# Hybrid transformer layer: attention, gated linear recurrence, gated merge, per-layer embedding

A Trainium2 kernel in Tile, and a series of changes to it. Each change is traced through the code, then its result is given.

The kernel projects 512 normalised tokens, runs four head pairs of softmax attention and four recurrent heads, merges both through sigmoid gates, and applies an output projection and a gated embedding. Each fp32 operand of the dense projections is split into a high and a low float32r part, and three matmuls per 128-deep slice accumulate in a PSUM bank. PE keeps the order in which the code traces its instructions; the other engines are mostly free to reorder ready work. The generators in `sides` (`recurrence`, `hgrn_rest`, `qk_norm`, `attention` and a few more) are interleaved with the dense projections by the model clock `now`, which `tick` advances by 0.681 per dense slice and `cost` by the price of side matmuls. Tagged pools hand out SBUF and PSUM slots, and NoSync edges made by `held` keep some instructions behind a dense matmul.

## The inputs

The reference program's inputs, by name, type and shape:

~~~text
x: float32 [1, 512, 1024]
p: float32 [1, 1, 512, 256]
norm_gain: float32 [1, 1024]
w_in: float32 [1, 1024, 6144]
q_norm_gain: float32 [1, 64]
k_norm_gain: float32 [1, 64]
rel_bias: float32 [32, 8]
hgrn_lb_logits: float32 [1, 512]
hgrn_out_gain: float32 [1, 512]
w_up_a: float32 [1, 512, 1024]
w_up_b: float32 [1, 512, 1024]
w_out: float32 [1, 1024, 1024]
w_ple: float32 [1, 256, 1024]
w_ple_gate: float32 [1, 1024, 1024]
~~~

## The kernel

This version passes the check below.

~~~python
import math
from contextlib import ExitStack
import numpy as np
import concourse.bass as bass
import concourse.tile as tile
from concourse import mybir
from concourse._compat import with_exitstack
from concourse.masks import make_identity
F32 = mybir.dt.float32
R = mybir.dt.float32r
I32 = mybir.dt.int32
AF = mybir.ActivationFunctionType
OP = mybir.AluOpType
AX = mybir.AxisListType
S = 512
D = 1024
KD = D // 128
NT = S // 128
HEADS = 8
HPAIRS = 4
GH = 4
PLE = 256
EPS = 1e-6
NEG = -1e30
LEVELS = (16, 8, 4, 2, 1)
STEPS = ((0, 1, 2), (3,))
PACE = (21.0, 21.0)
HP = 2.5
H0 = 8.0
HOP = 10.0
BESIDE = 30.0
LD = 2
LATE = 3
EARLY = (2, 3, 4, 5)
WARM = 9
XN = (0.6,) * 7 + (2.0, 0.6)
ORDER = [("bg", 0), ("ag", 0), ("bf", 1), ("bg", 1), ("ag", 1), ("gb", 0), ("bf", 2), ("gb", 1), ("gb", 2), ("bg", 2), ("ag", 2),
         ("gb", 3), ("bf", 3), ("gb", 4), ("gb", 5), ("bg", 3), ("ag", 3), ("ga", 0), ("ga", 1), ("gb", 6), ("gb", 7),
         ("ga", 4), ("ga", 2), ("ga", 3), ("ga", 5), ("ga", 6), ("ga", 7)] + [("ub", i) for i in range(KD)]
AHEAD = 150
FAR = 10
ENG = {mybir.EngineType.PE}
FIRST = {mybir.EngineType.Activation, mybir.EngineType.DVE, mybir.EngineType.SP}
NSMALL = 18
@with_exitstack
def hybrid_layer_kernel(
    ctx: ExitStack,
    tc: tile.TileContext,
    xT: bass.AP,
    xhead: bass.AP,
    pT: bass.AP,
    smalls: bass.AP,
    ed: bass.AP,
    masks: bass.AP,
    w_tok: bass.AP,
    w_tr: bass.AP,
    w_up: bass.AP,
    w_o: bass.AP,
    w_g: bass.AP,
    w_p: bass.AP,
    out: bass.AP,
):
    nc = tc.nc
    V, A, G, PE = nc.vector, nc.scalar, nc.gpsimd, nc.tensor
    cst = ctx.enter_context(tc.tile_pool(name="cst", bufs=1))
    sb = ctx.enter_context(tc.tile_pool(name="sb", bufs=1))
    psum = ctx.enter_context(tc.tile_pool(name="psum", bufs=1, space=bass.MemoryType.PSUM))
    ctx.enter_context(tc.manual_schedule(engines=ENG))
    scratch = ctx.enter_context(tc.tile_pool(name="scratch", bufs=2, space=bass.MemoryType.DRAM))
    BUFS = {"w": 2, "wh": 3, "wl": 3, "A": 16, "X": 16, "YB": 8, "H": 12, "T": 3, "Q": 4, "KT": 2, "SG": 4, "VV": 4, "s32": 1, "st": 1, "N": 1, "ps": 8}
    def unit(tag, name, dt=F32, shape=(128, 512)):
        return sb.tile(list(shape), dt, tag=tag, bufs=BUFS[tag], name=name)
    def bank(tag, name):
        return psum.tile([128, 512], F32, tag=tag, bufs={"mm": 3, "g": 2, "a": 3}[tag], name=name)
    now = [0.0]
    sides = []
    done = set()
    def spawn(gen, after=0.0):
        sides.append([now[0] + after, gen])
    def run_due():
        again = True
        while again:
            again = False
            for s_ in list(sides):
                w = s_[0]
                if callable(w):
                    if not w():
                        continue
                elif w > now[0]:
                    continue
                again = True
                try:
                    y = next(s_[1])
                    s_[0] = y if callable(y) else now[0] + y
                except StopIteration:
                    sides.remove(s_)
    def tick(us):
        now[0] += us
        run_due()
    def cost(us):
        now[0] += us
    def in_order(inst):
        tc.stamp_issue_order_token(inst.ins, "side")
    dense = []
    def held(inst):
        tc.add_manual_dep(inst.ins, dense[-1].ins.name,
                          mybir.DependencyInfo(mybir.DependencyClass.NoSync, mybir.DependencyReason.SCHED_ONLY))
        return inst
    def held_from(us, insts, until=None):
        def later():
            for inst in insts if until not in done else []:
                held(inst)
            yield 0.0
        spawn(later(), us)
    def drain(name):
        while name not in done:
            tick(0.5)
    sm = cst.tile([128, NSMALL], F32, name="sm")
    mkf = cst.tile([128, 32 + 32 * len(LEVELS)], F32, name="mkf")
    xr = []
    def load_x(k0, k1):
        for k in range(k0, k1):
            t = unit("H", f"xr{k}")
            nc.sync.dma_start(t, xT[k])
            xr.append(t)
    pb = cst.tile([128, 9, 512], F32, name="pb")
    xfirst = pb[:, 0, 0:272]
    raw0 = unit("w", "wf0", shape=(128, 2, 512))
    A.preload_act_table_set("natural_log_exp_and_others")
    with tc.high_priority():
        nc.scalar.dma_start(sm, smalls)
    warm = bank("g", "warm")
    one = nc.const_aps.tensor(1.0, (128, 128), F32)
    for i in range(WARM):
        PE.matmul(warm[:, 0:128], one, one, start=True, stop=True)
    epsc = cst.tile([128, 1], F32, name="epsc")
    V.memset(epsc, EPS)
    onec = cst.tile([128, 1], F32, name="onec")
    V.memset(onec, 1.0)
    ident = cst.tile([128, 128], F32, name="ident")
    make_identity(nc, ident)
    sc = cst.tile([128, NT, 128], F32, name="sc")
    G.memset(sc, 0.0)
    gain = sm[:, 0:8]
    kgain = sm[:, 9:10]
    ogain = sm[:, 10:14]
    lbl = sm[:, 14:18]
    eye = mkf[:, 0:32]
    mk = mkf[:, 32:].bitcast(I32).rearrange("p (l t) -> p l t", l=len(LEVELS))
    qgain = cst.tile([128, 1], F32, name="qgain")
    lb = cst.tile([128, 6, GH], F32, name="lb")
    lbv, ln1mlb = lb[:, 3], lb[:, 5]
    def lower_bound():
        V.tensor_scalar(qgain, sm[:, 8:9], 0.125, None, op0=OP.mult)
        V.tensor_copy(lb[:, 0], lbl)
        V.tensor_sub(lb[:, 1], lbl, lb[:, 0])
        A.activation(lb[:, 1], lb[:, 1], AF.Exp)
        V.reciprocal(lb[:, 2], lb[:, 1])
        V.tensor_mul(lb[:, 2], lb[:, 1], lb[:, 2])
        V.tensor_sub(lb[:, 3], lb[:, 2], lb[:, 2])
        V.tensor_scalar(lb[:, 4], lb[:, 3], -1.0, 1.0, op0=OP.mult, op1=OP.add)
        A.activation(lb[:, 5], lb[:, 4], AF.Ln)
    def split(hi, lo, src):
        A.activation(hi, src, AF.Copy)
        V.tensor_tensor(lo, src, hi.bitcast(F32), op=OP.subtract)
    def scale_split(hi, lo, src, g):
        A.activation(hi, src, AF.Copy, scale=g)
        V.scalar_tensor_tensor(lo, src, g, hi.bitcast(F32), op0=OP.mult, op1=OP.subtract)
    wseq, wraw, wtile, wpos = [], [], [], [0]
    late = []
    def w_sequence():
        wseq.extend((w_tok[g, kp], 2, 512) for g, kp in ((2, 0), (3, 0), (2, 1), (2, 2), (2, 3), (3, 1), (3, 2), (3, 3)))
        wseq.extend([(w_tr[0], KD, 128), (w_tr[4], KD, 128)])
        wseq.extend((w_tok[g, kp], 2, 512) for g in (0, 1) for kp in range(4))
        for kind, i in ORDER:
            if kind == "bf":
                wseq.extend([(w_tr[i], KD, 128), (w_tr[4 + i], KD, 128)])
            elif kind == "ub":
                wseq.append((w_up[i, 1], 4, 128))
            else:
                wseq.append((w_tr[{"bg": 12, "ag": 8, "ga": 16, "gb": 24}[kind] + i], KD, 128))
        for n in range(KD):
            wseq.append((w_up[n, 0], 4, 128))
        late.append(len(wseq))
        for n in range(KD):
            wseq.append((w_o[n], KD, 128))
        for n in range(KD):
            wseq.append((w_g[n], KD, 128))
    w_sequence()
    def w_load(upto):
        while len(wraw) <= min(upto, len(wseq) - 1):
            ap, kn, cols = wseq[len(wraw)]
            if len(wraw) >= late[0] or len(wraw) in EARLY:
                raw = unit("VV", f"wf{len(wraw)}", shape=(128, 2, 512)).rearrange("p a b -> p (a b)").rearrange(
                    "p (k c) -> p k c", k=kn)
            else:
                raw = unit("w", f"wf{len(wraw)}", shape=(128, kn, cols))
            (G if len(wraw) >= FAR else nc.sync).dma_start(raw, ap)
            wraw.append(raw)
    def w_split(upto):
        while len(wtile) <= min(upto, len(wseq) - 1):
            i = len(wtile)
            w_load(i)
            ap, kn, cols = wseq[i]
            hi = unit("wh", f"wh{i}", R, (128, kn, cols))
            lo = unit("wl", f"wl{i}", R, (128, kn, cols))
            split(hi, lo, wraw[i])
            wtile.append((hi, lo))
    def weight(ap, ahead=LD):
        i = wpos[0]
        wpos[0] += 1
        assert wseq[i][0] is ap or str(wseq[i][0]) == str(ap), i
        w_load(i + ahead + (LATE if i + ahead + LATE >= late[0] else 0))
        w_split(i + ahead)
        return wtile[i]
    def mm3(ps, wh, wl, xh, xl, kn, us=0.227):
        n, tot = 0, 3 * kn
        for k in range(kn):
            for a, b in ((wh, xh), (wh, xl), (wl, xh)):
                dense.append(PE.matmul(ps, a[:, k, :], b[k], start=(n == 0), stop=(n == tot - 1)))
                n += 1
            tick(3 * us)
    def sigmoid(dst, src):
        A.activation(dst, src, AF.Exp, scale=-1.0)
        A.activation(dst, dst, AF.Ln, bias=onec[:, 0:1])
        A.activation(dst, dst, AF.Exp, scale=-1.0)
    def rsqrt(y, t, ms):
        A.activation(t, ms, AF.Ln, bias=epsc[:ms.shape[0], 0:1])
        A.activation(y, t, AF.Exp, scale=-0.5)
        V.scalar_tensor_tensor(t, ms, EPS, y, op0=OP.add, op1=OP.mult)
        V.tensor_tensor(t, t, y, op=OP.mult)
        V.tensor_scalar(t, t, -0.5, 1.5, op0=OP.mult, op1=OP.add)
        V.tensor_tensor(y, y, t, op=OP.mult)
    def token_sums(sq, tmp, scale):
        V.transpose(tmp, sq)
        part = sb.tile([128, 16], F32, tag="n16", bufs=2, name="npart")
        V.tensor_reduce(part, tmp.rearrange("p (j c) -> p j c", c=32), axis=AX.X, op=OP.add)
        quad = sb.tile([32, 16, 4], F32, tag="n64", bufs=2, name="nquad")
        for i in range(4):
            A.activation(quad[:, :, i], part[32 * i:32 * i + 32], AF.Copy, scale=scale)
        ms = sb.tile([32, 16], F32, tag="n16", bufs=2, name="nms")
        V.tensor_reduce(ms, quad, axis=AX.X, op=OP.add)
        return ms
    def token_factor(ms):
        y = sb.tile([32, 16], F32, tag="n16b", bufs=2, name="ny")
        t = sb.tile([32, 16], F32, tag="n16b", bufs=2, name="nt")
        rsqrt(y, t, ms)
        return y
    def token_spread(dst, y):
        wide = sb.tile([128, 16], F32, tag="n16", bufs=2, name="nwide")
        for i in range(4):
            A.activation(wide[32 * i:32 * i + 32], y, AF.Copy)
        V.transpose(dst, wide[:, :, None].to_broadcast([128, 16, 32]))
    wraw.append(raw0)
    with tc.high_priority():
        nc.sync.dma_start(xfirst, xhead)
        for i in range(2):
            nc.sync.dma_start(raw0[:, 0, 256 * i:256 * i + 256], wseq[0][0][:, 0, 256 * i:256 * i + 256])
        x0 = unit("H", "xr0")
        xr.append(x0)
        nc.sync.dma_start(x0[:, 256:512], xT[0][:, 256:512])
        raw1 = unit("w", "wf1", shape=(128, 2, 512))
        wraw.append(raw1)
        nc.sync.dma_start(raw1[:, 0], wseq[1][0][:, 0])
        load_x(1, 2)
        nc.sync.dma_start(raw0[:, 1], wseq[0][0][:, 1])
        nc.sync.dma_start(raw1[:, 1], wseq[1][0][:, 1])
        load_x(2, 3)
    gh, gl, xh, xl = [], [], [], []
    rt = cst.tile([128, NT], F32, name="rt")
    def x_gain(k0, k1):
        for k in range(k0, k1):
            h_ = unit("A", f"gh{k}", R)
            l_ = unit("A", f"gl{k}", R)
            scale_split(h_, l_, xr[k], gain[:, k:k + 1])
            gh.append(h_)
            gl.append(l_)
    def w_halves(i):
        hi = unit("wh", f"wh{i}", R, (128, 2, 512))
        lo = unit("wl", f"wl{i}", R, (128, 2, 512))
        wtile.append((hi, lo))
        for kk in range(2):
            if i == 0 and kk == 0:
                c0, c1 = slice(0, 256), slice(256, 512)
                V.tensor_copy(hi[:, 0, c0], raw0[:, 0, c0])
                yield
                A.activation(hi[:, 0, c1], raw0[:, 0, c1], AF.Copy)
                for c in (c0, c1):
                    V.tensor_tensor(lo[:, 0, c], raw0[:, 0, c], hi[:, 0, c].bitcast(F32), op=OP.subtract)
                yield
                continue
            A.activation(hi[:, kk], wraw[i][:, kk], AF.Copy)
            V.tensor_tensor(lo[:, kk], wraw[i][:, kk], hi[:, kk].bitcast(F32), op=OP.subtract)
            yield
    ssum = unit("H", "ssum")
    rstd = unit("H", "rstd")
    def x_square(k):
        if k == 0:
            A.activation(ssum, xr[0], AF.Square)
            return
        t = unit("H", f"xsq{k}")
        A.activation(t, xr[k], AF.Square)
        V.tensor_tensor(ssum, ssum, t, op=OP.add)
    def x_normalise(rstd):
        def scaled(k):
            if k < KD:
                V.scalar_tensor_tensor(xr[k], xr[k], gain[:, k:k + 1], rstd, op0=OP.mult, op1=OP.mult)
        scaled(0)
        scaled(1)
        yield XN[0]
        for k in range(KD):
            h_ = unit("X", f"xh{k}", R)
            l_ = unit("X", f"xl{k}", R)
            split(h_, l_, xr[k])
            xh.append(h_)
            xl.append(l_)
            scaled(k + 2)
            yield XN[k + 1]
        done.add("x")
    def proj_tr(i, name):
        ws = weight(w_tr[i])
        ps = bank("mm", name)
        mm3(ps, ws[0], ws[1], xh, xl, KD)
        return ps
    def prod_tok(banks, xh, xl, w, k, kk, t):
        wh, wl = w
        s_ = slice(t * 128, t * 128 + 128)
        for i, (a, b) in enumerate(((xh[k], wh), (xl[k], wh), (xh[k], wl))):
            dense.append(PE.matmul(banks[t], a[:, s_], b[:, kk, :], start=(k == 0 and i == 0), stop=(k == KD - 1 and i == 2)))
        tick(0.681)
    def tok_pair(banks, xh, xl, ws, kp, one_by_one=False):
        w2 = [weight(w) for w in ws]
        if one_by_one:
            order = [(k2, kk, t) for k2 in range(2) for t in range(NT) for kk in range(2)]
        else:
            order = [(k2, kk, t) for h2 in (0, 2) for t in (h2, h2 + 1) for k2 in range(2) for kk in range(2)]
        for k2, kk, t in order:
            prod_tok(banks, xh, xl, w2[k2], 2 * (kp + k2) + kk, kk, t)
    def proj_tok(g, name, xh, xl):
        banks = [bank("mm" if t else "a", f"{name}{t}") for t in range(NT)]
        for kp in (0, 2):
            tok_pair(banks, xh, xl, [w_tok[g, kp], w_tok[g, kp + 1]], kp, kp == 0 and name == "ak")
        return banks
    def proj_values(xh, xl):
        bi = [bank("mm" if t < 3 else "a", f"bi{t}") for t in range(NT)]
        av = [bank("a" if t < 2 else "g", f"av{t}") for t in range(NT)]
        start(0)
        wb, wa = weight(w_tok[2, 0], 0), weight(w_tok[3, 0], 0)
        wh, wl = wb
        c0, c1 = slice(0, 256), slice(256, 512)
        for a, b, c in ((xh, wh, c0), (xl, wh, c0), (xh, wh, c1), (xl, wh, c1), (xh, wl, c0), (xh, wl, c1)):
            for t in range(2):
                PE.matmul(bi[t][:, c], a[0][:, t * 128:t * 128 + 128], b[:, 0, c],
                          start=(a is xh and b is wh and c == c0), stop=False)
        tick(1.44)
        for t in (2, 3):
            prod_tok(bi, xh, xl, wb, 0, 0, t)
        for banks, w, k in ((av, wa, 0), (bi, wb, 1), (av, wa, 1)):
            for t in range(NT):
                prod_tok(banks, xh, xl, w, k, k, t)
        for kp in range(1, 4):
            start(kp)
            w = weight(w_tok[2, kp], 0)
            for kk, t in [(kk, t) for t in range(NT) for kk in range(2)] if kp == 3 else \
                    [(kk, t) for kk in range(2) for t in range(NT)]:
                prod_tok(bi, xh, xl, w, 2 * kp + kk, kk, t)
        return bi, av
    def proj_av(av, xh, xl):
        w = weight(w_tok[3, 1])
        for kk in range(2):
            for t in range(NT):
                prod_tok(av, xh, xl, w, 2 + kk, kk, t)
        tok_pair(av, xh, xl, [w_tok[3, 2], w_tok[3, 3]], 2)
    def values(banks, name, scale=None):
        v = []
        for t in range(NT):
            if t % 2 == 0:
                pair = unit("VV", f"{name}v{t}", shape=(128, 2, 512))
            v.append(pair[:, t % 2])
            A.activation(v[t], banks[t], AF.Copy, scale=1.0 if scale is None else scale[:, t:t + 1])
        return v
    def silu_block(i, name):
        ps = proj_tr(i, name)
        t = unit("SG", name + "s")
        sigmoid(t, ps)
        V.tensor_tensor(t, t, ps, op=OP.mult)
        done.add(name)
        return t
    hg = {}
    hops = []
    runs = [1000]
    def beside_attention():
        seen, until = runs[0], now[0] + BESIDE
        if seen < 1000:
            yield lambda: runs[0] > seen or now[0] >= until
    def hgrn_gates(h, F, Q):
        a = unit("H", f"ha{h}")
        A.activation(a, F, AF.Abs)
        A.activation(a, a, AF.Exp, scale=-1.0)
        A.activation(a, a, AF.Ln, bias=onec[:, 0:1])
        um = unit("H", f"hu{h}")
        in_order(V.tensor_scalar(um, F, -1.0, 30.0, op0=OP.mult, op1=OP.min))
        A.activation(um, um, AF.Exp)
        A.activation(um, um, AF.Ln, bias=onec[:, 0:1], scale=lbv[:, h:h + 1])
        V.scalar_tensor_tensor(a, F, 0.0, a, op0=OP.min, op1=OP.subtract)
        kb = unit("H", f"hk{h}")
        V.tensor_tensor(kb, a, F, op=OP.subtract)
        A.activation(kb, kb, AF.Exp, bias=ln1mlb[:, h:h + 1])
        V.tensor_tensor(a, a, um, op=OP.add)
        cum = um
        for c in range(NT):
            s_ = slice(c * 128, c * 128 + 128)
            V.tensor_tensor_scan(cum[:, s_], onec.to_broadcast([128, 128]), a[:, s_], 0.0, OP.mult, OP.add)
        q = a
        sigmoid(q, Q)
        V.tensor_tensor(q, q, Q, op=OP.mult)
        hg[h] = (kb, q, cum)
    def hgrn_intra(h):
        kb, q, cum = hg[h]
        def kq(b):
            x = unit("Q", f"hx{h}_{b}")
            n = S // (2 * b)
            def v(t, half):
                return t.rearrange("p (n two b) -> p n two b", two=2, b=b)[:, :, half, :]
            ref = v(cum, 0)[:, :, b - 1:b].to_broadcast([128, n, b])
            if b > 1:
                in_order(V.tensor_tensor(v(x, 0), ref, v(cum, 0), op=OP.subtract))
                V.tensor_tensor(v(x, 1), v(cum, 1), ref, op=OP.subtract)
                A.activation(x, x, AF.Exp)
                V.tensor_tensor(v(x, 0), v(kb, 0), v(x, 0), op=OP.mult)
            else:
                in_order(V.tensor_tensor(v(x, 1), v(cum, 1), v(cum, 0), op=OP.subtract))
                A.activation(v(x, 1), v(x, 1), AF.Exp)
                A.activation(v(x, 0), v(kb, 0), AF.Copy)
            V.tensor_tensor(v(x, 1), v(q, 1), v(x, 1), op=OP.mult)
            return x
        def queries(t, b):
            return t.rearrange("p (n two b) -> p n two b", two=2, b=b)[:, :, 1, :]
        def diag(dst, l, r, b=None):
            for c in range(NT):
                for g in range(4):
                    o = c * 128 + 32 * g
                    d, m = dst[32 * g:32 * g + 32, c, :], r[:, o:o + 32]
                    if b:
                        d, m = queries(d, b), queries(m, b)
                    PE.matmul(d, l[:, o:o + 32], m, start=True, stop=True)
            cost(0.25 if b else 0.4)
        s32 = unit("s32", f"s32{h}", shape=(128, NT, 32))
        def pred(li, src):
            def half(t):
                return t.rearrange("p c (n two b) -> p c n two b", two=2, b=LEVELS[li])[:, :, :, 1, :]
            V.copy_predicated(half(s32), half(mk[:, li, None, :].to_broadcast([128, NT, 32])), half(src))
        k64 = kq(64)
        yield HP
        k32 = kq(32)
        yield HP
        k1 = kq(1)
        yield HP
        k16 = kq(16)
        yield HP
        yield from beside_attention()
        while hops:
            hops.pop()()
        lpb = bank("g", f"lpb{h}").rearrange("p (l c t) -> p l c t", l=4, c=NT)
        big = lpb[:, 2:4].rearrange("p l c t -> p (l c t)").rearrange("p (c t) -> p c t", c=NT)
        lpa = bank("g", f"lpa{h}").rearrange("p (l c t) -> p l c t", l=4, c=NT)
        for c in range(NT):
            for half in range(2):
                o, i = c * 128 + 32 * half, 64 * (c % 2) + 32 * half
                PE.matmul(big[i:i + 32, c // 2, :], k64[:, o:o + 32], k64[:, c * 128 + 64:c * 128 + 128],
                          start=True, stop=True)
        for c in range(NT):
            for half in range(2):
                o, i = c * 128 + 64 * half, 64 * (c % 2) + 32 * half
                PE.matmul(big[i:i + 32, 2 + c // 2, 0:32], k32[:, o:o + 32], k32[:, o + 32:o + 64], start=True, stop=True)
        cost(0.3)
        diag(lpb[:, 1], kb, q)
        diag(lpb[:, 0], k1, k1, 1)
        diag(lpa[:, 0], k16, k16, 16)
        V.tensor_tensor(s32, lpb[:, 1], eye[:, None, :].to_broadcast([128, NT, 32]), op=OP.mult)
        scv = sc.rearrange("p (i two) t -> p i two t", two=2)
        for par in range(2):
            i = 64 * par
            A.activation(scv[0:64, :, par, 64:128], big[i:i + 64, 0:2, :], AF.Copy)
            for half in range(2):
                j = 64 * half
                A.activation(scv[j:j + 32, :, par, j + 32:j + 64], big[i + 32 * half:i + 32 * half + 32, 2:4, 0:32], AF.Copy)
        pred(4, lpb[:, 0])
        yield HP
        nk = 3 * 128
        def turned_keys():
            kd = unit("KT", f"hkd{h}")
            cv = cum.rearrange("p (c t) -> p c t", c=NT)
            k3 = kd[:, :nk].rearrange("p (c t) -> p c t", c=3)
            V.tensor_tensor(k3, cv[:, 0:3, 127:128].to_broadcast([128, 3, 128]), cv[:, 0:3, :], op=OP.subtract)
            A.activation(kd[:, :nk], kd[:, :nk], AF.Exp)
            V.tensor_tensor(kd[:, :nk], kd[:, :nk], kb[:, :nk], op=OP.mult)
            kts = unit("KT", f"hkt{h}")
            V.transpose(kts[:, :nk].rearrange("p (b c k) -> p b c k", b=4, c=3),
                        kd[:, :nk].rearrange("p (c b k) -> p b c k", c=3, b=4))
            there = scratch.tile([128, 4, 96], F32, tag="turn", name=f"hkt{h}there")
            nc.sync.dma_start(there.rearrange("p b f -> p (b f)"), kts[:, :nk])
            for b in range(4):
                nc.sync.dma_start(kts[32 * b:32 * b + 32, :nk].rearrange("p (g f) -> p g f", g=4),
                                  there.rearrange("(g s) b f -> b s g f", g=4)[b])
            return kd, kts
        if h:
            kd, kts = turned_keys()
            yield HP
        ks = []
        for b in (8, 4, 2):
            ks.append(kq(b))
            yield HP
        if not h:
            kd, kts = turned_keys()
        yield 4.0 if h else 8.0
        A.activation(cum, cum, AF.Exp)
        V.tensor_tensor(q[:, 128:], q[:, 128:], cum[:, 128:], op=OP.mult)
        turned = A.activation(kd[:, :nk].rearrange("p (c g k) -> p g c k", c=3, g=4),
                              kts[:, :nk].rearrange("p (g c k) -> p g c k", g=4, c=3), AF.Copy)
        held(turned) if h == 0 else held_from(2.0, [turned], f"hds{h}")
        yield from beside_attention()
        for i, k_ in enumerate(ks):
            diag(lpa[:, 1 + i], k_, k_, LEVELS[1 + i])
        for i in range(4):
            pred(i, lpa[:, i])
        for g in range(4):
            s_ = slice(32 * g, 32 * g + 32)
            A.activation(sc[s_, :, s_], s32[s_], AF.Copy)
        hg[h] += (kd,)
    def hgrn_out(h, vb, sbg):
        kb, q, cum, kd = hg[h][:4]
        hv = slice(h * 128, h * 128 + 128)
        dsp = bank("g", f"hds{h}")
        done.add(f"hds{h}")
        for c in range(3):
            PE.matmul(dsp[:, c * 128:c * 128 + 128], kd[:, c * 128:c * 128 + 128], vb[c][:, hv],
                      start=True, stop=True)
        cost(0.65)
        st = unit("st", f"st{h}", shape=(128, 3, 128))
        V.tensor_copy(st[:, 0], dsp[:, 0:128])
        for c in (1, 2):
            e = c * 128 + 127
            V.scalar_tensor_tensor(st[:, c], st[:, c - 1], cum[:, e:e + 1], dsp[:, c * 128:c * 128 + 128],
                                   op0=OP.mult, op1=OP.add)
        op_ = []
        def products():
            op_.append(bank("mm", f"hop{h}"))
            for c in range(NT):
                s_ = slice(c * 128, c * 128 + 128)
                PE.matmul(op_[0][:, s_], vb[c][:, hv], sc[:, c, :], start=True, stop=(c == 0))
                if c:
                    PE.matmul(op_[0][:, s_], st[:, c - 1], q[:, s_], start=False, stop=True)
            cost(1.5)
        if h < GH - 1:
            hops.append(products)
            yield lambda: op_
        else:
            yield HOP
            products()
        op_ = op_[0]
        o = unit("YB", f"ho{h}")
        y = unit("N", f"hy{h}")
        A.activation(o, op_, AF.Square)
        gated = f"bg{h}" in done
        if gated:
            V.scalar_tensor_tensor(sbg[h], op_, ogain[:, h:h + 1], sbg[h], op0=OP.mult, op1=OP.mult)
        token_spread(y, token_factor(token_sums(o, y, 1.0 / 128)))
        if gated:
            V.tensor_tensor(sbg[h], sbg[h], y, op=OP.mult)
        else:
            V.scalar_tensor_tensor(o, op_, ogain[:, h:h + 1], y, op0=OP.mult, op1=OP.mult)
        hg[h] += (None if gated else o,)
    def hgrn_gated(h, sbg, res):
        yield lambda: f"bg{h}" in done and (h == 0 or f"yb{h - 1}" in done)
        sb_, o = sbg[h], hg[h][4]
        if o is not None:
            V.tensor_tensor(sb_, sb_, o, op=OP.mult)
        h_ = unit("YB", f"ybh{h}", R)
        l_ = unit("YB", f"ybl{h}", R)
        split(h_, l_, sb_)
        res.append((h_, l_))
        done.add(f"yb{h}")
    def hgrn_rest(h, vb, sbg, res):
        yield from hgrn_out(h, vb, sbg)
        yield from hgrn_gated(h, sbg, res)
    def recurrence(vb, sbg, res):
        for h in range(GH):
            yield lambda: h in hg
            if h == 0:
                yield H0
            yield from hgrn_intra(h)
            spawn(hgrn_rest(h, vb, sbg, res))
            yield HP
    def qk_norm(name, banks, g, res):
        hs = [unit("A", f"{name}h{i}", R) for i in range(HPAIRS)]
        ls = [unit("A", f"{name}l{i}", R) for i in range(HPAIRS)]
        raws = []
        ss = cst.tile([128, NT, HEADS], F32, name=name + "ss")
        y = cst.tile([128, NT, HEADS], F32, name=name + "y")
        t_ = cst.tile([128, NT, HEADS], F32, name=name + "t")
        for t in range(NT):
            raw = pb[:, (0 if name == "q" else 4) + t]
            with tc.high_priority(offset=AHEAD):
                A.activation(raw, banks[t], AF.Copy)
            sq = pb[:, ((8, 4, 5) if name == "q" else (8, 0, 1))[t % 3]]
            A.activation(sq, raw, AF.Square)
            V.tensor_reduce(ss[:, t], sq.rearrange("p (h d) -> p h d", h=HEADS), axis=AX.X, op=OP.add)
            raws.append(raw)
        V.tensor_scalar(ss, ss, 1.0 / 64, None, op0=OP.mult)
        rsqrt(y, t_, ss)
        for t in range(NT):
            r3 = raws[t].rearrange("p (h d) -> p h d", h=HEADS)
            V.tensor_tensor(r3, r3, y[:, t, :, None].to_broadcast([128, HEADS, 64]), op=OP.mult)
        yield 14.0
        for i in range(HPAIRS):
            tp = bank("a", f"{name}tp{i}")
            for t in range(NT):
                PE.transpose(tp[:, t * 128:t * 128 + 128], raws[t][:, i * 128:i * 128 + 128], ident)
            cost(0.44)
            with tc.high_priority(offset=AHEAD):
                scale_split(hs[i], ls[i], tp, g)
            res.append((hs[i], ls[i]))
            yield 1.3
        done.add(name)
    def attention(qn, kn, va, sags, res):
        def place(qb, j):
            return {0: (j, 0), 1: (2, 256 * j), 2: (j, 128), 3: (j, 0)}[qb]
        def tiles(step):
            return 2 + (len(STEPS[step]) > 1)
        Z0, PT0 = (3, 2), (6, 4)
        def scores(hp, step):
            (qh, ql), (kh, kl) = qn[hp], kn[hp]
            nt = tiles(step)
            sps = [bank("a", f"s{hp}{step}{i}") for i in range(nt)]
            extra = bank("mm", f"s{hp}{step}x") if nt > 2 else None
            def where(qb, j):
                b_, o = place(qb, j)
                return (extra, 0) if (qb, j) == (1, 1) else (sps[b_], o)
            for qb in STEPS[step]:
                nk = 128 * (qb + 1)
                for i in range(3):
                    for j in range(2):
                        js = slice(64 * j, 64 * j + 64)
                        b_, o = where(qb, j)
                        PE.matmul(b_[:, o:o + nk], (qh, ql, qh)[i][js, qb * 128:qb * 128 + 128], (kh, kh, kl)[i][js, :nk],
                                  start=(i == 0), stop=(i == 2))
            cost(sum(3 * max(0.107, (qb + 1) * 0.0538) for qb in STEPS[step]))
            return where
        def softmax(hp, step, T, where):
            nt = tiles(step)
            z = pb[:, Z0[step]:Z0[step] + nt].rearrange("p t f -> p (t f)").rearrange("p (b t f) -> p b t f", b=4, t=nt)
            with tc.high_priority(offset=AHEAD):
                left = [sum(place(qb, j)[0] == b for qb in STEPS[step] for j in range(2)) for b in range(nt)]
                for qb, j in [(qb, j) for qb in STEPS[step] for j in range(2)]:
                    b_, o = place(qb, j)
                    nk = 128 * (qb + 1)
                    p_ = pb[:, b_, o:o + nk]
                    st = unit("ps", f"ps{hp}{qb}{j}", shape=(128, 4))
                    s_, so = where(qb, j)
                    in_order(V.tensor_tensor_reduce(p_, s_[:, so:so + nk], T[j][:, nk - 1::-1], -1.0, 3e38,
                                                    OP.add, OP.min, st[:, 0:1]))
                    A.activation(p_, p_, AF.Exp, bias=st[:, 0:1], scale=-1.0, accum_out=st[:, 1:2])
                    V.reciprocal(st[:, 2:3], st[:, 1:2])
                    A.activation(p_, p_, AF.Copy, scale=st[:, 2:3])
                    left[b_] -= 1
                    if left[b_] == 0:
                        V.transpose(z[:, :, b_, :].rearrange("p b (n c) -> p b n c", c=32),
                                    pb[:, b_].rearrange("p (n b c) -> p b n c", b=4, c=32))
            return z
        def sorted_groups(step, z):
            nt = tiles(step)
            pt = pb[:, PT0[step]:PT0[step] + nt].rearrange("p t f -> p (t f)").rearrange("p (a t f) -> p a t f", a=4, t=nt)
            with tc.high_priority(offset=AHEAD):
                for a in range(4):
                    for b in range(4):
                        nc.sync.dma_start(pt[32 * b:32 * b + 32, a], z[32 * a:32 * a + 32, b])
            return pt.rearrange("p a t (n c) -> p a (t n) c", c=32)
        def out_values(hp, pts):
            o = bank("mm", f"o{hp}")
            for step, pt in enumerate(pts):
                for qb in STEPS[step]:
                    qs = slice(qb * 128, qb * 128 + 128)
                    for kb in range(qb + 1):
                        for j in range(2):
                            h0 = hp * 128 + 64 * j
                            b_, o0 = place(qb, j)
                            PE.matmul(o[64 * j:64 * j + 64, qs], va[kb][:, h0:h0 + 64], pt[:, :, 4 * b_ + o0 // 128 + kb, :],
                                      start=(kb == 0), stop=(kb == qb))
            cost(1.5)
            sag = sags[hp]
            V.tensor_tensor(sag, o, sag, op=OP.mult)
            h_ = unit("A", f"yah{hp}", R)
            l_ = unit("A", f"yal{hp}", R)
            split(h_, l_, sag)
            res.append((h_, l_))
            done.add(f"ya{hp}")
        while not {"q", "k"} <= done:
            yield lambda: {"q", "k"} <= done
        yield 3.0
        runs[0] = 0
        NS = len(STEPS)
        steps = [(hp, i) for hp in range(HPAIRS) for i in range(NS)]
        T, pts = {}, {}
        for n in range(len(steps) + 1):
            if n >= 1:
                yield PACE[steps[n - 1][1]]
            if n < len(steps):
                hp, i = steps[n]
                if i == 0:
                    for j in range(2):
                        t = unit("T", f"bias{hp}{j}")
                        row = ed[2 * hp + j:2 * hp + j + 1, :]
                        held(nc.sync.dma_start(t, bass.AP(tensor=row.tensor, offset=row.offset,
                                                          ap=[[1, 128], [1, 512]])))
                        T[hp, j] = t
                where = scores(hp, i)
            if n >= 1 and steps[n - 1][1] == NS - 1:
                ho = steps[n - 1][0]
                while f"ag{ho}" not in done:
                    yield lambda: f"ag{ho}" in done
                out_values(ho, [pts.pop(n - NS + i_) for i_ in range(NS)])
            if n < len(steps):
                pts[n] = sorted_groups(i, softmax(hp, i, [T[hp, 0], T[hp, 1]], where))
            runs[0] += 1
        runs[0] += 1000
    def start(kp):
        if kp == 0:
            h_ = unit("A", "gh0", R)
            l_ = unit("A", "gl0", R)
            gh.append(h_)
            gl.append(l_)
            w0, w1 = w_halves(0), w_halves(1)
            next(w0)
            scale_split(h_[:, 0:256], l_[:, 0:256], xfirst[:, 0:256], xfirst[:, 256:257])
            next(w0)
            scale_split(h_[:, 256:512], l_[:, 256:512], xr[0][:, 256:512], gain[:, 0:1])
            t = unit("H", "xr3")
            V.memset(t[:, 0:1], 0.0)
            next(w1)
            nc.sync.dma_start(t, xT[3])
            xr.append(t)
            x_gain(1, 2)
            next(w0)
            w_load(2)
            load_x(4, 6)
            nc.sync.dma_start(x0[:, 0:256], xT[0][:, 0:256])
            next(w1)
            w_load(3)
            load_x(6, KD)
            x_gain(2, 3)
            w_split(2)
        elif kp == 1:
            x_gain(3, 4)
            x_square(0)
            x_square(1)
            x_gain(4, 5)
            w_load(4)
            w_split(3)
            x_square(2)
            x_gain(5, 6)
        elif kp == 2:
            x_square(3)
            x_gain(6, 7)
            w_load(5)
            w_split(4)
            x_square(4)
            x_gain(7, 8)
            x_square(5)
            x_square(6)
            x_square(7)
        else:
            ms = token_sums(ssum, unit("H", "xtr"), 1.0 / D)
            w_split(5)
            y = token_factor(ms)
            for i in range(4):
                A.activation(rt[32 * i:32 * i + 32], y.rearrange("p (c i) -> p c i", i=4)[:, :, i], AF.Copy)
            token_spread(rstd, y)
            w_split(6)
            nc.sync.dma_start(mkf[:, 0:32], masks[:, 0:32])
            nc.sync.dma_start(mkf[:, 32:], masks[:, 32:])
    ya, yb, qn, kn, sags, sbgs = [], [], [], [], [], []
    with tc.manual_schedule(engines=FIRST):
        bi, av = proj_values(gh, gl)
    vb = values(bi, "bi", rt)
    with tc.manual_schedule(engines={mybir.EngineType.DVE}):
        norm = x_normalise(rstd)
        spawn(norm, next(norm))
        proj_av(av, gh, gl)
        drain("x")
    va = values(av, "av", rt)
    lower_bound()
    spawn(recurrence(vb, sbgs, yb))
    def head(i):
        f_ = proj_tr(i, f"bf{i}")
        q_ = proj_tr(4 + i, f"bq{i}")
        hgrn_gates(i, f_, q_)
    head(0)
    spawn(qk_norm("q", proj_tok(0, "aq", xh, xl), qgain[:, 0:1], qn))
    spawn(qk_norm("k", proj_tok(1, "ak", xh, xl), kgain, kn))
    spawn(attention(qn, kn, va, sags, ya))
    def up(i, n, ys, name):
        ws = weight(w_up[n, i])
        ps = bank("mm", name)
        mm3(ps, ws[0], ws[1], [y[0] for y in ys], [y[1] for y in ys], 4)
        return ps
    sg = {}
    for kind, i in ORDER:
        if kind == "bf":
            head(i)
        elif kind == "bg":
            sbgs.append(silu_block(12 + i, f"bg{i}"))
        elif kind == "ag":
            sags.append(silu_block(8 + i, f"ag{i}"))
        elif kind == "ub":
            drain(f"yb{GH - 1}")
            ps = up(1, i, yb, f"ub{i}")
            V.tensor_tensor(sg["gb", i], ps, sg["gb", i], op=OP.mult)
        else:
            ps = proj_tr({"ga": 16, "gb": 24}[kind] + i, f"{kind}{i}")
            sg[kind, i] = unit("A" if kind == "ga" and i < 4 else "H", f"s{kind}{i}")
            sigmoid(sg[kind, i], ps)
    mh, ml = [], []
    for n in range(KD):
        ga, gb = sg["ga", n], sg["gb", n]
        drain(f"ya{HPAIRS - 1}")
        ps = up(0, n, ya, f"ua{n}")
        h_ = unit("YB", f"mh{n}", R)
        l_ = unit("A", f"ml{n}", R)
        with tc.high_priority(offset=AHEAD):
            V.tensor_tensor(ga, ps, ga, op=OP.mult)
            V.tensor_tensor(ga, ga, gb, op=OP.add)
            split(h_, l_, ga)
        mh.append(h_)
        ml.append(l_)
    hh, hl, hf = [], [], []
    for n in range(KD):
        ws = weight(w_o[n])
        xres = unit("T", f"xres{n}")
        nc.sync.dma_start(xres, xT[n])
        ps = bank("mm", f"h{n}")
        mm3(ps, ws[0], ws[1], mh, ml, KD)
        t = unit("H", f"hf{n}")
        V.tensor_tensor(t, ps, xres, op=OP.add)
        h_ = unit("X", f"hh{n}", R)
        l_ = unit("X", f"hl{n}", R)
        split(h_, l_, t)
        hh.append(h_)
        hl.append(l_)
        hf.append(t)
    ph, pl = [], []
    for k in range(2):
        t = unit("A", f"pf{k}")
        for i in range(2 - k):
            w = 256 * (1 + k)
            nc.sync.dma_start(t[:, w * i:w * i + w], pT[:, k, w * i:w * i + w])
        h_ = unit("A", f"ph{k}", R)
        l_ = unit("A", f"pl{k}", R)
        split(h_, l_, t)
        ph.append(h_)
        pl.append(l_)
    for n in range(KD):
        if n % 2 == 0:
            pw = pb[:, n // 2].rearrange("p (a b c) -> p a b c", a=2, b=2)
            nc.sync.dma_start(pw, w_p[n // 2])
            pwh = unit("SG", f"pwh{n}", R, (128, 2, 2, 128))
            pwl = unit("T", f"pwl{n}", R, (128, 2, 2, 128))
            split(pwh, pwl, pw)
        ws = weight(w_g[n])
        pe = bank("a", f"pe{n}")
        parts = 1 if n < KD - 1 else 2
        w = 512 // parts
        for i in range(parts):
            s_ = slice(i * w, i * w + w)
            def ple():
                mm3(pe[:, s_], pwh[:, n % 2], pwl[:, n % 2], [a[:, s_] for a in ph], [a[:, s_] for a in pl], 2)
            last = i == 1
            if not last:
                ple()
            ps = bank("mm", f"g{n}_{i}")
            mm3(ps[:, :w], ws[0], ws[1], [a[:, s_] for a in hh], [a[:, s_] for a in hl], KD)
            if last:
                ple()
            t = unit("Q", f"sg{n}_{i}")
            A.activation(t[:, :w], ps[:, :w], AF.Sigmoid)
            V.tensor_tensor(t[:, :w], t[:, :w], pe[:, s_], op=OP.mult)
            V.tensor_tensor(t[:, :w], t[:, :w], hf[n][:, s_], op=OP.add)
            nc.sync.dma_start(out[n][:, s_], t[:, :w])
def _blocks(w, kn):
    n = w.shape[1] // 128
    return w.reshape(kn, 128, n, 128).transpose(2, 1, 0, 3)
def _bucket(n):
    if n < 16:
        return n
    return min(31, 16 + int(math.log(n / 16) / math.log(128) * 16))
def kernel(**inputs):
    import numpy as _np
    import concourse.bacc as _bacc
    import concourse.tile as _tile
    from concourse import mybir as _mybir
    from concourse.bass_utils import run_bass_kernel_spmd as _run
    g = {n: _np.asarray(a) for n, a in inputs.items()}
    w_in = g["w_in"][0]
    col = lambda i: w_in[:, 512 * i:512 * i + 512]
    tok = _np.stack([col(i).reshape(4, 2, 128, 512).transpose(0, 2, 1, 3) for i in (0, 1, 6, 2)])
    tr = _blocks(_np.concatenate([col(5), col(4), col(3), col(7), w_in[:, 4096:]], axis=1), KD)
    up = _np.stack([_blocks(g["w_up_a"][0], 4), _blocks(g["w_up_b"][0], 4)], axis=1)
    wple = _blocks(g["w_ple"][0], 2).reshape(4, 2, 128, 2, 128).transpose(0, 2, 1, 3, 4)
    fm = lambda v: v.reshape(-1, 128).T
    smalls = _np.concatenate([
        fm(g["norm_gain"][0]),
        _np.concatenate([g["q_norm_gain"][0]] * 2)[:, None],
        _np.concatenate([g["k_norm_gain"][0]] * 2)[:, None],
        fm(g["hgrn_out_gain"][0]), fm(g["hgrn_lb_logits"][0])], axis=1)
    ed = _np.full((HEADS, 640), NEG, _np.float32)
    ed[:, 127:639] = g["rel_bias"].T[:, [_bucket(r) for r in range(512)]]
    i32 = _np.arange(32)
    mk = _np.zeros((128, len(LEVELS), 32), _np.float32)
    for li, b in enumerate(LEVELS):
        l = b.bit_length() - 1
        m = (((i32[:, None] >> l) ^ (i32[None, :] >> l)) == 1) & (i32[None, :] > i32[:, None])
        mk[:, li, :] = _np.tile(m, (4, 1))
    eye = _np.tile(_np.eye(32, dtype=_np.float32), (4, 1))
    ins = [
        ("xT", g["x"][0].T.reshape(KD, 128, S)),
        ("xhead", _np.concatenate([g["x"][0, :256, :128].T, _np.repeat(g["norm_gain"][0, :128, None], 16, axis=1)], axis=1)),
        ("pT", g["p"][0, 0].T.reshape(2, 128, S).transpose(1, 0, 2)),
        ("smalls", smalls), ("ed", ed),
        ("masks", _np.concatenate([eye, mk.reshape(128, -1)], axis=1)),
        ("w_tok", tok), ("w_tr", tr), ("w_up", up), ("w_o", _blocks(g["w_out"][0], KD)),
        ("w_g", _blocks(g["w_ple_gate"][0], KD)), ("w_p", wple),
    ]
    nc = _bacc.Bacc("TRN2", target_bir_lowering=False, num_devices=1)
    arrays, args = {}, []
    for name, a in ins:
        a = _np.ascontiguousarray(a)
        arrays[f"in_{name}_dram"] = a
        args.append(nc.dram_tensor(f"in_{name}_dram", a.shape, _mybir.dt.from_np(a.dtype), kind="ExternalInput").ap())
    args.append(nc.dram_tensor("out_0_dram", (KD, 128, S), F32, kind="ExternalOutput").ap())
    with _tile.TileContext(nc, schedule_with_timeline_sim=True) as tc:
        hybrid_layer_kernel(tc, *args)
    r = _run(nc, [arrays], core_ids=[0])
    got = _np.asarray(r.results[0]["out_0_dram"]).reshape(1, D, S)
    return _np.ascontiguousarray(got.transpose(0, 2, 1))
~~~

## The check

Each version is built for the chip and then run in the instruction-level simulator with its race detector on. The run must end, and the outputs must be finite and agree with the reference within bounds. A version can fail by a data race (a PSUM bank conflict among them), a semaphore race, a deadlock, NaN or inf, wrong values, a read of memory that it has not written, or a refusal by the build. The simulator fills memory that was never written with NaN and refuses most reads of bytes that still belong to an earlier tile. Tile gives a tile its slot at its first write; tiles of one tag take their slots in the order in which the code first writes them, while other ready work may be reordered; a deadlock over slots is found when the kernel is built.

## Change 1, to the kernel above

~~~diff
--- before.py
+++ after.py
@@ -24,10 +24,10 @@
 NEG = -1e30
 LEVELS = (16, 8, 4, 2, 1)
 STEPS = ((0, 1, 2), (3,))
-PACE = (21.0, 21.0)
+PACE = (20.0, 21.0)
 HP = 2.5
 H0 = 8.0
-HOP = 10.0
+HOP = 9.0
 BESIDE = 30.0
 LD = 2
 LATE = 3
@@ -217,7 +217,7 @@
         n, tot = 0, 3 * kn
         for k in range(kn):
             for a, b in ((wh, xh), (wh, xl), (wl, xh)):
-                dense.append(PE.matmul(ps, a[:, k, :], b[k], start=(n == 0), stop=(n == tot - 1)))
+                PE.matmul(ps, a[:, k, :], b[k], start=(n == 0), stop=(n == tot - 1))
                 n += 1
             tick(3 * us)
     def sigmoid(dst, src):
@@ -387,7 +387,6 @@
         done.add(name)
         return t
     hg = {}
-    hops = []
     runs = [1000]
     def beside_attention():
         seen, until = runs[0], now[0] + BESIDE
@@ -459,8 +458,6 @@
         k16 = kq(16)
         yield HP
         yield from beside_attention()
-        while hops:
-            hops.pop()()
         lpb = bank("g", f"lpb{h}").rearrange("p (l c t) -> p l c t", l=4, c=NT)
         big = lpb[:, 2:4].rearrange("p l c t -> p (l c t)").rearrange("p (c t) -> p c t", c=NT)
         lpa = bank("g", f"lpa{h}").rearrange("p (l c t) -> p l c t", l=4, c=NT)
@@ -513,7 +510,7 @@
             yield HP
         if not h:
             kd, kts = turned_keys()
-        yield 4.0 if h else 8.0
+        yield 6.0 if h else 8.0
         A.activation(cum, cum, AF.Exp)
         V.tensor_tensor(q[:, 128:], q[:, 128:], cum[:, 128:], op=OP.mult)
         turned = A.activation(kd[:, :nk].rearrange("p (c g k) -> p g c k", c=3, g=4),
@@ -543,22 +540,14 @@
             e = c * 128 + 127
             V.scalar_tensor_tensor(st[:, c], st[:, c - 1], cum[:, e:e + 1], dsp[:, c * 128:c * 128 + 128],
                                    op0=OP.mult, op1=OP.add)
-        op_ = []
-        def products():
-            op_.append(bank("mm", f"hop{h}"))
-            for c in range(NT):
-                s_ = slice(c * 128, c * 128 + 128)
-                PE.matmul(op_[0][:, s_], vb[c][:, hv], sc[:, c, :], start=True, stop=(c == 0))
-                if c:
-                    PE.matmul(op_[0][:, s_], st[:, c - 1], q[:, s_], start=False, stop=True)
-            cost(1.5)
-        if h < GH - 1:
-            hops.append(products)
-            yield lambda: op_
-        else:
-            yield HOP
-            products()
-        op_ = op_[0]
+        yield HOP
+        op_ = bank("g", f"hop{h}")
+        for c in range(NT):
+            s_ = slice(c * 128, c * 128 + 128)
+            PE.matmul(op_[:, s_], vb[c][:, hv], sc[:, c, :], start=True, stop=(c == 0))
+            if c:
+                PE.matmul(op_[:, s_], st[:, c - 1], q[:, s_], start=False, stop=True)
+        cost(1.5)
         o = unit("YB", f"ho{h}")
         y = unit("N", f"hy{h}")
         A.activation(o, op_, AF.Square)
@@ -601,8 +590,7 @@
         t_ = cst.tile([128, NT, HEADS], F32, name=name + "t")
         for t in range(NT):
             raw = pb[:, (0 if name == "q" else 4) + t]
-            with tc.high_priority(offset=AHEAD):
-                A.activation(raw, banks[t], AF.Copy)
+            A.activation(raw, banks[t], AF.Copy)
             sq = pb[:, ((8, 4, 5) if name == "q" else (8, 0, 1))[t % 3]]
             A.activation(sq, raw, AF.Square)
             V.tensor_reduce(ss[:, t], sq.rearrange("p (h d) -> p h d", h=HEADS), axis=AX.X, op=OP.add)
~~~

The change has each head's `hop` products wait `HOP` and fill a `"g"` bank, dropping the `hops` queue, stops `mm3` appending to `dense`, and alters several pacing and priority settings. Two things are to be checked: whether every head's `hop` products are traced before the next `hgrn_intra` overwrites `sc`, and whether `lpb`, `lpa`, `hds` and `hop` share two `"g"` banks without a circular wait.

When `hgrn_intra(h)` ends, `hgrn_rest(h, ...)` is spawned at once: the `hds` matmuls cost 0.65 and `yield HOP` adds 9.0, so `hop` is due 9.65 later. `recurrence` meanwhile yields `HP` once, and the next `hgrn_intra` yields it four times before its first copy into `sc`: 12.5, to which `beside_attention` can only add. For head 0 the next `hgrn_intra` must also wait for `head(1)`. Every `hop` is traced before `sc` is rewritten.

The `"g"` tiles are first written in the order `lpb`, `lpa`, `hds`, `hop`, and PE keeps trace order. `lpb` is read by the `eye` product, the `sc` copies and `pred(4, ...)`; `lpa` by the other `pred` calls, its last `diag` standing before `hds`; `hds` by `st`; `hop` by the square and the gain product. All these readers are on ACT or DVE and need no later matmul.

`kd` is held on `dense[-1]`, now always a `prod_tok` product traced before `hds`. The single `st` slot waits for the previous head's `hop`, also earlier. Every wait points backwards in PE order.

Verdict: it passes the check.

Result: the version passed the check.

## Change 2, on top of change 1

~~~diff
--- before.py
+++ after.py
@@ -217,7 +217,7 @@
         n, tot = 0, 3 * kn
         for k in range(kn):
             for a, b in ((wh, xh), (wh, xl), (wl, xh)):
-                PE.matmul(ps, a[:, k, :], b[k], start=(n == 0), stop=(n == tot - 1))
+                dense.append(PE.matmul(ps, a[:, k, :], b[k], start=(n == 0), stop=(n == tot - 1)))
                 n += 1
             tick(3 * us)
     def sigmoid(dst, src):
@@ -489,7 +489,7 @@
             kd = unit("KT", f"hkd{h}")
             cv = cum.rearrange("p (c t) -> p c t", c=NT)
             k3 = kd[:, :nk].rearrange("p (c t) -> p c t", c=3)
-            V.tensor_tensor(k3, cv[:, 0:3, 127:128].to_broadcast([128, 3, 128]), cv[:, 0:3, :], op=OP.subtract)
+            held(V.tensor_tensor(k3, cv[:, 0:3, 127:128].to_broadcast([128, 3, 128]), cv[:, 0:3, :], op=OP.subtract))
             A.activation(kd[:, :nk], kd[:, :nk], AF.Exp)
             V.tensor_tensor(kd[:, :nk], kd[:, :nk], kb[:, :nk], op=OP.mult)
             kts = unit("KT", f"hkt{h}")
@@ -510,12 +510,12 @@
             yield HP
         if not h:
             kd, kts = turned_keys()
-        yield 6.0 if h else 8.0
+        yield 6.0 if h else 16.0
         A.activation(cum, cum, AF.Exp)
         V.tensor_tensor(q[:, 128:], q[:, 128:], cum[:, 128:], op=OP.mult)
         turned = A.activation(kd[:, :nk].rearrange("p (c g k) -> p g c k", c=3, g=4),
                               kts[:, :nk].rearrange("p (g c k) -> p g c k", g=4, c=3), AF.Copy)
-        held(turned) if h == 0 else held_from(2.0, [turned], f"hds{h}")
+        held(turned) if h == 0 else held_from(5.0, [turned], f"hds{h}")
         yield from beside_attention()
         for i, k_ in enumerate(ks):
             diag(lpa[:, 1 + i], k_, k_, LEVELS[1 + i])
@@ -540,7 +540,7 @@
             e = c * 128 + 127
             V.scalar_tensor_tensor(st[:, c], st[:, c - 1], cum[:, e:e + 1], dsp[:, c * 128:c * 128 + 128],
                                    op0=OP.mult, op1=OP.add)
-        yield HOP
+        yield 3.0
         op_ = bank("g", f"hop{h}")
         for c in range(NT):
             s_ = slice(c * 128, c * 128 + 128)
~~~

The change has `mm3` append to `dense` again, holds the first subtraction of `turned_keys`, lengthens two waits before and on `turned`, and shortens the wait before `hop`. Two things are to be checked: whether `turned` is held only on matmuls that PE issues before the `hds` matmuls reading `kd`, and whether head 0's `hop` precedes in PE order every matmul needing the `"H"` or `"SG"` slots it frees.

`held(turned)` for head 0 takes a product of block `bg0` that is already traced. For other heads `later` ties `turned` only while `f"hds{h}"` is not in `done`, and `done.add(f"hds{h}")` stands ahead of the `hds` matmuls. If `later` finds the mark absent, `dense[-1]` was traced before `hds`; if present, it adds no edge. The held subtraction of `turned_keys` also takes a product already traced. PE keeps trace order, so each edge names a matmul that `hds` follows anyway.

`turned_keys` of head 0 runs at 42.74, counted from `spawn(recurrence(...))`. The wait of 16.0 ends at 58.74, in the second tick of `bg0` (80 ticks precede `ORDER`, plus 2.96 of cost). `diag` 0.75, `hds` 0.65 and 3.0 put `hop` in that block's seventh tick.

`"H"` has twelve slots: heads 0 to 2 take nine and `gb0` to `gb2` three, so `gb3` is the first to need one from head 0. `"SG"` has four: `bg0`, `ag0`, `bg1`, `ag1`; `bg2` is the fifth. Both blocks come long after `bg0`, so neither stands ahead of that `hop`.

Verdict: it passes the check.

Result: the version passed the check.

## Change 3, on top of change 2

~~~diff
--- before.py
+++ after.py
@@ -106,9 +106,9 @@
         tc.add_manual_dep(inst.ins, dense[-1].ins.name,
                           mybir.DependencyInfo(mybir.DependencyClass.NoSync, mybir.DependencyReason.SCHED_ONLY))
         return inst
-    def held_from(us, insts, until=None):
+    def held_from(us, insts):
         def later():
-            for inst in insts if until not in done else []:
+            for inst in insts:
                 held(inst)
             yield 0.0
         spawn(later(), us)
@@ -515,7 +515,7 @@
         V.tensor_tensor(q[:, 128:], q[:, 128:], cum[:, 128:], op=OP.mult)
         turned = A.activation(kd[:, :nk].rearrange("p (c g k) -> p g c k", c=3, g=4),
                               kts[:, :nk].rearrange("p (g c k) -> p g c k", g=4, c=3), AF.Copy)
-        held(turned) if h == 0 else held_from(5.0, [turned], f"hds{h}")
+        held_from(5.0 if h else 0.0, [turned])
         yield from beside_attention()
         for i, k_ in enumerate(ks):
             diag(lpa[:, 1 + i], k_, k_, LEVELS[1 + i])
@@ -529,7 +529,6 @@
         kb, q, cum, kd = hg[h][:4]
         hv = slice(h * 128, h * 128 + 128)
         dsp = bank("g", f"hds{h}")
-        done.add(f"hds{h}")
         for c in range(3):
             PE.matmul(dsp[:, c * 128:c * 128 + 128], kd[:, c * 128:c * 128 + 128], vb[c][:, hv],
                       start=True, stop=True)
@@ -540,7 +539,7 @@
             e = c * 128 + 127
             V.scalar_tensor_tensor(st[:, c], st[:, c - 1], cum[:, e:e + 1], dsp[:, c * 128:c * 128 + 128],
                                    op0=OP.mult, op1=OP.add)
-        yield 3.0
+        yield HOP
         op_ = bank("g", f"hop{h}")
         for c in range(NT):
             s_ = slice(c * 128, c * 128 + 128)
~~~

The change removes the `until` guard from `held_from` and the `hds` marks in `done`, holds `turned` through `held_from` for every head, and restores `HOP` before `hop`. Two things are to be checked: whether `dense[-1]`, when `later` reads it, is always a matmul that PE issues before the `hds` matmuls reading `kd`, and whether each `hop` is traced before the next head rewrites `sc`.

`later` reads `dense[-1]` when it runs, and `mm3` keeps appending. For head 0 it is due at once and stands in `sides` before `hgrn_rest(0, ...)`, so its product precedes `hds`. For head 1, attention ends `scores(0, 1)` and is due 21.0 later. `hgrn_intra(1)` resumes in that tick: products 1.2, five `HP` of four 0.681 ticks (13.62) and 6.0 in nine ticks (6.129) make 20.949, so `turned` is traced one tick before attention's next step. That tick 0.681, `scores(1, 0)` 1.128, `out_values(0)` 1.5, three `diag` 0.75 and `hds` 0.65 sum to 4.709, under 5.0. The `hds` matmuls are traced inside `bg2`; `later` runs a tick later, after three more `bg2` products.

PE keeps trace order. Head 1's `hds` waits for `kd`, `turned` waits for that `bg2` product, and the product stands behind `hds`. The `bg2` weights keep one of three `"wh"` slots, so a later split waits; the four `"Q"` tiles of `hgrn_intra(2)` stay unread, so its fifth waits.

At the second place `hop` is due after 9.65 against 12.5 for the next `sc` copy. The circle stands at the first place alone.

Verdict: it deadlocks.

Result: the version deadlocked.

~~~text
DeadlockException: Deadlock detected!
Tile wf64_3832 (needed by I-3833, InstDMACopy from kernel.py::198) is waiting for a slot of tag 'VV' of pool 'sb' (bufs=4); all of that tag's slots are held by avv0_532, avv2_535, biv0_393, biv2_396.
Tile wh32_2105 (needed by I-2107, InstActivation from kernel.py::164) is waiting for a slot of tag 'wh' of pool 'sb' (bufs=3); all of that tag's slots are held by wh29_1812, wh30_1859, wh31_1894.
Tile wf34_2232 (needed by I-2233, InstDMACopy from kernel.py::198) is waiting for a slot of tag 'w' of pool 'sb' (bufs=2); all of that tag's slots are held by wf32_2103, wf33_2150.
Tile hx2_8_2407 (needed by I-2409, InstTensorTensor from kernel.py::427) is waiting for a slot of tag 'Q' of pool 'sb' (bufs=4); all of that tag's slots are held by hx2_16_2197, hx2_1_2134, hx2_32_2116, hx2_64_2086.
[cut]
~~~

## Change 4, on top of change 1

~~~diff
--- before.py
+++ after.py
@@ -217,7 +217,7 @@
         n, tot = 0, 3 * kn
         for k in range(kn):
             for a, b in ((wh, xh), (wh, xl), (wl, xh)):
-                PE.matmul(ps, a[:, k, :], b[k], start=(n == 0), stop=(n == tot - 1))
+                dense.append(PE.matmul(ps, a[:, k, :], b[k], start=(n == 0), stop=(n == tot - 1)))
                 n += 1
             tick(3 * us)
     def sigmoid(dst, src):
@@ -551,20 +551,13 @@
         o = unit("YB", f"ho{h}")
         y = unit("N", f"hy{h}")
         A.activation(o, op_, AF.Square)
-        gated = f"bg{h}" in done
-        if gated:
-            V.scalar_tensor_tensor(sbg[h], op_, ogain[:, h:h + 1], sbg[h], op0=OP.mult, op1=OP.mult)
         token_spread(y, token_factor(token_sums(o, y, 1.0 / 128)))
-        if gated:
-            V.tensor_tensor(sbg[h], sbg[h], y, op=OP.mult)
-        else:
-            V.scalar_tensor_tensor(o, op_, ogain[:, h:h + 1], y, op0=OP.mult, op1=OP.mult)
-        hg[h] += (None if gated else o,)
+        V.scalar_tensor_tensor(o, op_, ogain[:, h:h + 1], y, op0=OP.mult, op1=OP.mult)
+        hg[h] += (o,)
     def hgrn_gated(h, sbg, res):
         yield lambda: f"bg{h}" in done and (h == 0 or f"yb{h - 1}" in done)
         sb_, o = sbg[h], hg[h][4]
-        if o is not None:
-            V.tensor_tensor(sb_, sb_, o, op=OP.mult)
+        V.tensor_tensor(sb_, sb_, o, op=OP.mult)
         h_ = unit("YB", f"ybh{h}", R)
         l_ = unit("YB", f"ybl{h}", R)
         split(h_, l_, sb_)
~~~

The change has `mm3` append to `dense` again and always forms the normalised output in `o`, leaving the multiplication into `sbg` to `hgrn_gated`. Two things are to be checked: whether `held_from` ties `turned` only to matmuls that PE issues before the `hds` matmuls reading `kd`, and whether the `"g"` bank of `hop`, now read until `y` is ready, is freed without needing any later PE work.

Head 0's `turned` is held at once on a product already traced. For head 1, `turned` is traced one tick before the attention step of `scores(1, 0)`, and `later` is due 2.0 after it. In that step the tick 0.681, `scores` 1.128 and `out_values(0)` 1.5 carry `now` 3.309 on, so `later`, behind `attention` in `sides`, runs in the same pass, before `hgrn_intra` traces the last `diag` calls and `hds`. In any case `f"hds{h}"` in `done` stops `later` once `hds` is traced. So `dense[-1]` always stands ahead of `hds` on PE.

The `hop` bank is read by the square into `o` and by `V.scalar_tensor_tensor(o, op_, ...)`. Between them lie `token_sums`, `token_factor` and `token_spread`, all on ACT and DVE. The one `"N"` slot of `y` comes free at the previous head's gain product. `ho` finds a `"YB"` slot: at head 3 six pair tiles and `ho` make seven of eight.

The product with `sbg` reads `o` in SBUF, not the bank, so waiting for `bg{h}` does not hold it. The next `lpb` and `lpa` take the slots of `hds` and `hop` without later matmuls.

Verdict: it passes the check.

Result: the version passed the check.
